# A change to a kernel

A Trainium2 kernel in Tile. Each change is traced through the code before it is run; then its result is given, and at the end why.

## The inputs

From the reference program:

~~~python
D_MODEL = 1024
BATCH = 1
SEQ = 512
DEPTH = 1
MEM_LEN = 256
CONV_W = D_MODEL
CONV_K = 3
SB_HEADS = 8
SB_HEAD_DIM = 128
SB_W = SB_HEADS * SB_HEAD_DIM
Q_BLOCK = 128
X_HEADS = 4
X_HEAD_DIM = D_MODEL // X_HEADS
D_FF = 2816
RMS_EPS = 1e-6
PROJ_SIZES = (CONV_W, CONV_W, CONV_W, SB_W, SB_W, SB_W, D_MODEL, D_MODEL)
kernel_name = 'hybrid_conv_stickbreak_macaron_layer'
_drawn_inputs = setup_inputs
def setup_inputs(seed: int = 0) -> dict:
    key = jax.random.key(seed)
    ks = jax.random.split(key, 21)
    f32 = jnp.float32
    def dense(k, shape):
        return jax.random.normal(k, shape, f32) * (shape[0] ** -0.5)
    def gain(k):
        return 1.0 + 0.01 * jax.random.normal(k, (D_MODEL,), f32)
    return {
        'x': jax.random.normal(ks[0], (BATCH, SEQ, D_MODEL), f32),
        'mem': jax.random.normal(ks[1], (BATCH, MEM_LEN, D_MODEL), f32),
        'g_ffn1': gain(ks[2]),
        'w_ffn1_gu': dense(ks[3], (D_MODEL, 2 * D_FF)),
        'w_ffn1_down': dense(ks[4], (D_FF, D_MODEL)),
        'g_mix': gain(ks[5]),
        'w_in': dense(ks[6], (D_MODEL, sum(PROJ_SIZES))),
        'b_gate': 0.01 * jax.random.normal(ks[7], (2 * D_MODEL,), f32),
        'conv_w': jax.random.normal(ks[8], (CONV_K, CONV_W), f32) * (CONV_K ** -0.5),
        'w_conv_out': dense(ks[9], (CONV_W, D_MODEL)),
        'w_attn_out': dense(ks[10], (SB_W, D_MODEL)),
        'w_o': dense(ks[11], (D_MODEL, D_MODEL)),
        'g_cross': gain(ks[12]),
        'g_mem': gain(ks[13]),
        'w_cq': dense(ks[14], (D_MODEL, D_MODEL)),
        'w_ckv': dense(ks[15], (D_MODEL, 2 * D_MODEL)),
        'w_co': dense(ks[16], (D_MODEL, D_MODEL)),
        'g_ffn2': gain(ks[17]),
        'w_ffn2_gu': dense(ks[18], (D_MODEL, 2 * D_FF)),
        'w_ffn2_down': dense(ks[19], (D_FF, D_MODEL)),
        'g_final': gain(ks[20]),
    }
def setup_inputs(seed=0):
    import zlib
    import numpy as np
    out = dict(_drawn_inputs(seed))
    spreads = {}
    factors = {'g_ffn1': 8.0,
     'g_mix': 6.147,
     'b_gate': 33.378,
     'g_cross': 64.0,
     'g_mem': 64.0,
     'g_ffn2': 64.0,
     'g_final': 34.837}
    for name, (base, spread) in spreads.items():
        noise = np.random.default_rng([zlib.crc32(name.encode()), seed]).standard_normal(out[name].shape)
        drawn = base * np.exp(spread * noise) if base else spread * noise
        out[name] = __import__('jax').numpy.asarray(drawn.astype(out[name].dtype))
    for name, factor in factors.items():
        out[name] = (out[name] * factor).astype(out[name].dtype)
    return out
~~~

## The kernel

This version passes the check below. Lines that stand in the diff are not repeated here, as marked.

~~~python
from contextlib import ExitStack
import concourse.bass as bass
import concourse.tile as tile
from concourse import mybir
from concourse._compat import with_exitstack
from concourse.masks import make_identity
F32 = mybir.dt.float32
F32R = mybir.dt.float32r
I32 = mybir.dt.int32
AF = mybir.ActivationFunctionType
ALU = mybir.AluOpType
AX = mybir.AxisListType
P = 128
S = 512
D = 1024
KC = D // P
M = 256
FF = 2816
FC = FF // P
HEADS = 8
XH = 4
EPS = 1e-6
G_FFN1, G_MIX, G_CROSS, G_MEM, G_FFN2, G_FINAL = (8 * i for i in range(6))
# ... lines 24 to 38 stand in the diff
        return f"{base}{names[base]}"
    def act_tile(dt=F32, shape=(P, S)):
# ... lines 41 to 46 stand in the diff
        return cst[:, base + i:base + i + 1]
    ident = cpool.tile([P, P], F32, name="ident")
# ... lines 49 to 67 stand in the diff
        else:
            nc.scalar.activation(hi, src, AF.Copy, scale=scale)
    def split_lo(lo, src, hi, scale=None):
        if scale is None:
            nc.vector.tensor_tensor(out=lo, in0=src, in1=hi.bitcast(F32), op=ALU.subtract)
# ... lines 73 to 141 stand in the diff
                nc.tensor.matmul(ps[:, t:t + 1], self.acc[:, t * P:(t + 1) * P], ones[:, 0:1],
                                 start=True, stop=True)
            v = spool.tile([P, nt], F32, tag="nv", name=nm("nv"))
            nc.vector.tensor_scalar(out=v, in0=ps[:, :nt], scalar1=1.0 / D, scalar2=EPS, op0=ALU.mult, op1=ALU.add)
            yi = spool.tile([P, nt], I32, tag="nyi", name=nm("nyi"))
            nc.vector.tensor_scalar(out=yi, in0=v.bitcast(I32), scalar1=1, scalar2=None,
                                    op0=ALU.logical_shift_right)
            y0 = spool.tile([P, nt], I32, tag="ny0", name=nm("ny0"))
            nc.vector.tensor_scalar(out=y0, in0=yi, scalar1=-1.0, scalar2=float(0x5F3759DF),
                                    op0=ALU.mult, op1=ALU.add)
            y = y0.bitcast(F32)
            for _ in range(3):
                a = spool.tile([P, nt], F32, tag="na", name=nm("na"))
# ... lines 155 to 282 stand in the diff
                                       op0=ALU.mult, op1=ALU.add)
# ... lines 284 to 411 stand in the diff
    return np.ascontiguousarray(w.reshape(2, 4, P, n, 512).transpose(3, 0, 2, 1, 4).reshape(n, 2, P, 2048))
def kernel(**inputs):
    import numpy as np
    import concourse.bacc as bacc
    from concourse.bass_utils import run_bass_kernel_spmd
    i = {k: np.asarray(v) for k, v in inputs.items()}
    cb, cc, cx, q, k, v, gc, gs = (i["w_in"][:, D * n:D * (n + 1)] for n in range(8))
    def chan(a):
        return a.reshape(-1, P).T
    consts = np.concatenate(
        [chan(i[n]) for n in ("g_ffn1", "g_mix", "g_cross", "g_mem", "g_ffn2", "g_final", "b_gate")]
# ... lines 423 to 445 stand in the diff
    for name, a in arrays.items():
        a = np.ascontiguousarray(a)
        feed[f"in_{name}"] = a
        args.append(nc.dram_tensor(f"in_{name}", a.shape, mybir.dt.from_np(a.dtype), kind="ExternalInput").ap())
    args.append(nc.dram_tensor("out_t", (KC, P, S), F32, kind="ExternalOutput").ap())
    with tile.TileContext(nc) as tc:
        layer_kernel(tc, *args)
    r = run_bass_kernel_spmd(nc, [feed], core_ids=[0])
    return np.ascontiguousarray(r.results[0]["out_t"].reshape(D, S).T).reshape(1, S, D)
~~~

## The check

Each version is built for the chip and then run in the instruction-level simulator with its race detector on. The run must end, and the outputs must be finite and agree with the reference within bounds. A version can fail by a data race, a semaphore race, a deadlock, NaN or inf, wrong values, a read of memory that it has not written, or a refusal by the build. The simulator fills memory that was never written with NaN and refuses most reads of bytes that still belong to an earlier tile. Tile gives a tile its slot at its first write; tiles of one tag take their slots in the order in which the code first writes them, while other ready work may be reordered; a deadlock over slots is found when the kernel is built. The race detector takes semaphore waits and drains, with what follows from them, as order. Queue order serves between TensorE's matmuls and transposes, except in the row-tile case below; on another engine it does not order a compute instruction's write after an earlier compute instruction's read, whatever the distance. It also counts as data races, when nothing orders them, two engines on one PSUM bank and 32-partition quadrant, reads included; two matmuls from different row tiles of one tiling mode into one bank and quadrant; and two Pool instructions in which different Q7 cores both read or both write the same 16 partitions, the cores being counted from each operand's start partition. A wait on an engine's compute instruction covers its earlier compute instructions. Most reads of SBUF or PSUM bytes last written under another tensor's name are refused, padding included.

## Change 1, to the kernel above

~~~diff
--- before.py
+++ after.py
@@ -24,15 +24,17 @@
 B_GC, B_GS = 48, 56
 CW = 64
 NCONST = 88
+DOWN = ((0, 8), (8, 7), (15, 7))
+AHEAD = 2
 @with_exitstack
 def layer_kernel(ctx, tc, xt, memt, consts, w_gu1, w_dn1, w_qk, w_v, w_cx, w_cb, w_gate,
                  w_mix, w_o, w_ck, w_cv, w_cq, w_co, w_gu2, w_dn2, out):
     nc = tc.nc
     cpool = ctx.enter_context(tc.tile_pool(name="cpool", bufs=1))
     wpool = ctx.enter_context(tc.tile_pool(name="wpool", bufs=3))
-    apool = ctx.enter_context(tc.tile_pool(name="apool", bufs=66))
+    apool = ctx.enter_context(tc.tile_pool(name="apool", bufs=68))
     spool = ctx.enter_context(tc.tile_pool(name="spool", bufs=4))
-    psum = ctx.enter_context(tc.tile_pool(name="psum", bufs=8, space=bass.MemoryType.PSUM))
+    psum = ctx.enter_context(tc.tile_pool(name="psum", bufs=5, space=bass.MemoryType.PSUM))
     names = {}
     def nm(base):
         names[base] = names.get(base, 0) + 1
@@ -41,6 +43,8 @@
         return apool.tile(list(shape), dt, tag="A", name=nm("a"))
     def bank(shape=(P, S)):
         return psum.tile(list(shape), F32, tag="ps", name=nm("ps"))
+    def zbank():
+        return psum.tile([P, S], F32, tag="z", name=nm("z"), bufs=3)
     cst = cpool.tile([P, NCONST], F32, name="cst")
     nc.scalar.dma_start(out=cst, in_=consts)
     def col(base, i):
@@ -49,19 +53,24 @@
     make_identity(nc, ident)
     ones = cpool.tile([P, P], F32, name="ones")
     nc.gpsimd.memset(ones, 1.0)
+    fence = cpool.tile([P, S], F32, name="fence")
+    nc.gpsimd.memset(fence, 1.0)
+    nc.gpsimd.affine_select(out=fence[:, :P], in_=fence[:, :P], pattern=[[1, P]], compare_op=ALU.is_gt,
+                            fill=0.0, base=0, channel_multiplier=-1)
+    nc.gpsimd.affine_select(out=fence[:, 2 * P:], in_=fence[:, 2 * P:], pattern=[[1, 2 * P]],
+                            compare_op=ALU.is_gt, fill=0.0, base=-P, channel_multiplier=-1)
+    ceil = cpool.tile([P, S], F32, name="ceil")
     negones = cpool.tile([P, P], F32R, name="negones")
-    nc.vector.tensor_scalar(out=negones, in0=ones, scalar1=-1.0, scalar2=None, op0=ALU.mult)
-    tri = cpool.tile([P, P], F32, name="tri")
-    nc.gpsimd.affine_select(out=tri, in_=ones, pattern=[[-1, P]], compare_op=ALU.is_ge, fill=0.0,
-                            base=0, channel_multiplier=1)
     negtri = cpool.tile([P, P], F32R, name="negtri")
-    nc.vector.tensor_scalar(out=negtri, in0=tri, scalar1=-1.0, scalar2=None, op0=ALU.mult)
-    causal = cpool.tile([P, 2 * P], F32, name="causal")
-    nc.gpsimd.memset(causal, 1.0)
-    nc.gpsimd.affine_select(out=causal, in_=causal, pattern=[[1, 2 * P]], compare_op=ALU.is_gt, fill=0.0,
-                            base=-P, channel_multiplier=-1)
-    ceil = cpool.tile([P, 2 * P], F32, name="ceil")
-    nc.vector.tensor_scalar(out=ceil, in0=causal, scalar1=1.0e4, scalar2=-1.0e4, op0=ALU.mult, op1=ALU.add)
+    def late_constants():
+        tri = act_tile(F32, (P, P))
+        nc.gpsimd.affine_select(out=tri, in_=ones, pattern=[[-1, P]], compare_op=ALU.is_ge, fill=0.0,
+                                base=0, channel_multiplier=1)
+        nc.vector.tensor_scalar(out=negones, in0=ones, scalar1=-1.0, scalar2=None, op0=ALU.mult)
+        nc.vector.tensor_scalar(out=negtri, in0=tri, scalar1=-1.0, scalar2=None, op0=ALU.mult)
+        nc.vector.tensor_scalar(out=ceil, in0=fence, scalar1=1.0e4, scalar2=-1.0e4, op0=ALU.mult, op1=ALU.add)
+    def mul(out_, a, b):
+        nc.vector.tensor_tensor(out=out_, in0=a, in1=b, op=ALU.mult)
     def split_hi(hi, src, scale=None):
         if scale is None:
             nc.scalar.activation(hi, src, AF.Copy)
@@ -73,69 +82,115 @@
         else:
             nc.vector.scalar_tensor_tensor(out=lo, in0=src, scalar=scale, in1=hi.bitcast(F32),
                                            op0=ALU.mult, op1=ALU.subtract)
-    def split(src, scale=None, shape=(P, S)):
-        hi = act_tile(F32R, shape)
-        lo = act_tile(F32R, shape)
+    def split(src, scale=None):
+        hi = act_tile(F32R)
+        lo = act_tile(F32R)
         split_hi(hi, src, scale)
         split_lo(lo, src, hi, scale)
         return hi, lo
-    def weights(src, nk, width, pieces=1):
-        n = nk * width
-        raw = wpool.tile([P, 2048], F32, tag="raw", name=nm("raw"), bufs=2)
-        cut = [n * i // pieces for i in range(pieces + 1)]
-        for a, b in zip(cut, cut[1:]):
-            nc.sync.dma_start(out=raw[:, a:b], in_=src[:, a:b])
-        per = 1024 // width
-        k = 0
-        while k < nk:
-            m = min(per, nk - k)
-            hi = wpool.tile([P, 1024], F32R, tag="whi", name=nm("whi"))
-            lo = wpool.tile([P, 1024], F32R, tag="wlo", name=nm("wlo"))
-            part = raw[:, k * width:(k + m) * width]
-            split_hi(hi[:, :m * width], part)
-            split_lo(lo[:, :m * width], part, hi[:, :m * width])
-            yield (hi[:, :m * width].rearrange("p (k c) -> p k c", c=width),
-                   lo[:, :m * width].rearrange("p (k c) -> p k c", c=width), k, m)
-            k += m
+    def split_narrow(src, scale=None):
+        t = act_tile(F32R)
+        hi, lo = t[:, :M], t[:, M:]
+        split_hi(hi, src, scale)
+        split_lo(lo, src, hi, scale)
+        return hi, lo
     def mm3(ps, wh, wl, xh, xl, first, last):
         nc.tensor.matmul(ps, wh, xh, start=first, stop=False)
         nc.tensor.matmul(ps, wh, xl, start=False, stop=False)
         nc.tensor.matmul(ps, wl, xh, start=False, stop=last)
-    def pair(src, xs, nk=KC, ps=None, k0=0, ktot=None, n=S, pieces=1):
-        ktot = nk if ktot is None else ktot
-        ps = [bank((P, n)), bank((P, n))] if ps is None else ps
-        for hi, lo, a, m in weights(src, nk, 256, pieces):
-            for j in range(2):
-                for k in range(m):
-                    xh, xl = xs[k0 + a + k]
-                    c = slice(j * P, (j + 1) * P)
-                    mm3(ps[j], hi[:, k, c], lo[:, k, c], xh, xl, k0 + a + k == 0, k0 + a + k == ktot - 1)
-        return ps
-    def rows(src, xs, ntok):
-        ps = [bank() for _ in range(ntok)]
-        for q in range(2):
-            for hi, lo, a, m in weights(src[q], 4, 512):
+    prog = []
+    def step(fn, block=None, half=0, width=P):
+        prog.append((fn, block, half, width))
+    def run():
+        order = [n for n, s in enumerate(prog) if s[1] is not None]
+        blocks = []
+        for n in order:
+            if not any(b is prog[n][1] for b in blocks):
+                blocks.append(prog[n][1])
+        raws, parts = [], {}
+        def load():
+            block = blocks[len(raws)]
+            raw = wpool.tile([P, 2048], F32, tag="raw", name=nm("raw"), bufs=2)
+            nc.sync.dma_start(out=raw[:, :block.shape[-1]], in_=block)
+            raws.append(raw)
+        def prepare(n):
+            _, block, half, width = prog[n]
+            at = next(i for i, b in enumerate(blocks) if b is block)
+            while len(raws) < min(at + 2, len(blocks)):
+                load()
+            m = block.shape[-1] // 2
+            hi = wpool.tile([P, 1024], F32R, tag="whi", name=nm("whi"))
+            lo = wpool.tile([P, 1024], F32R, tag="wlo", name=nm("wlo"))
+            src = raws[at][:, half * m:(half + 1) * m]
+            split_hi(hi[:, :m], src)
+            split_lo(lo[:, :m], src, hi[:, :m])
+            parts[n] = tuple(t[:, :m].rearrange("p (k c) -> p k c", c=width) for t in (hi, lo))
+        ready = used = 0
+        for n, (fn, block, _, _) in enumerate(prog):
+            want = 0 if n == 0 else used + 1 if block is None else used + 1 + AHEAD
+            while ready < min(want, len(order)):
+                prepare(order[ready])
+                ready += 1
+            if block is None:
+                fn()
+            else:
+                fn(*parts.pop(n))
+                used += 1
+    held = []
+    def evacuate(fn):
+        if held:
+            held.append(fn)
+        else:
+            fn()
+    def hold():
+        held.append(None)
+    def release():
+        fns = held[1:]
+        held.clear()
+        for fn in fns:
+            fn()
+    def tile_step(block, half, xs, evac, n=S, k0=0, ktot=KC, box=None):
+        box = {} if box is None else box
+        def fn(hi, lo):
+            nk = hi.shape[1]
+            if k0 == 0:
+                box["ps"] = bank((P, n))
+            ps = box["ps"]
+            for k in range(nk):
+                mm3(ps, hi[:, k, :], lo[:, k, :], *xs[k0 + k], k0 + k == 0, k0 + k == ktot - 1)
+            if k0 + nk == ktot:
+                evacuate(lambda: evac(ps))
+        step(fn, block, half)
+    def rows_steps(blocks, xs, ntok, evac):
+        ps = {}
+        blocks = [blocks[0], blocks[1]]
+        for q in range(4):
+            def fn(hi, lo, q=q):
                 for t in range(ntok):
-                    for k in range(m):
-                        kk = 4 * q + a + k
+                    if q == 0:
+                        ps[t] = bank()
+                    c = slice(t * P, (t + 1) * P)
+                    for k in range(2):
+                        kk = 2 * q + k
                         xh, xl = xs[kk]
-                        c = slice(t * P, (t + 1) * P)
                         nc.tensor.matmul(ps[t], xh[:, c], hi[:, k, :], start=kk == 0, stop=False)
                         nc.tensor.matmul(ps[t], xh[:, c], lo[:, k, :], start=False, stop=False)
                         nc.tensor.matmul(ps[t], xl[:, c], hi[:, k, :], start=False, stop=kk == KC - 1)
-        return ps
+                    if q == 3:
+                        evacuate(lambda t=t: evac(t, ps[t]))
+            step(fn, blocks[q // 2], q % 2, 512)
     class Norm:
         def __init__(self, n=S):
             self.n, self.acc = n, None
         def add(self, h):
             if self.acc is None:
-                self.acc = spool.tile([P, self.n], F32, tag=f"acc{self.n}", name=nm("acc"), bufs=1)
+                self.acc = spool.tile([P, S], F32, tag="acc", name=nm("acc"), bufs=2)[:, :self.n]
                 nc.scalar.activation(self.acc, h, AF.Square)
             else:
-                sq = spool.tile([P, self.n], F32, tag=f"sq{self.n}", name=nm("sq"), bufs=1)
+                sq = act_tile()[:, :self.n]
                 nc.scalar.activation(sq, h, AF.Square)
                 nc.vector.tensor_tensor(out=self.acc, in0=self.acc, in1=sq, op=ALU.add)
-        def finish(self):
+        def reduce(self):
             nt = self.n // P
             ps = bank((P, 4))
             for t in range(nt):
@@ -155,128 +210,187 @@
                 nc.vector.scalar_tensor_tensor(out=a, in0=y, scalar=-0.5, in1=y, op0=ALU.mult, op1=ALU.mult)
                 b = spool.tile([P, nt], F32, tag="nb", name=nm("nb"))
                 nc.vector.tensor_tensor(out=b, in0=a, in1=v, op=ALU.mult)
-                y2 = spool.tile([P, nt], F32, tag="ny", name=nm("ny"))
+                y2 = spool.tile([P, nt], F32, tag="ny", name=nm("ny"), bufs=8)
                 nc.vector.scalar_tensor_tensor(out=y2, in0=b, scalar=1.5, in1=y, op0=ALU.add, op1=ALU.mult)
                 y = y2
             self.cols = y
+            self.dg = act_tile()[:, :self.n]
+            for t in range(nt):
+                nc.vector.tensor_scalar(out=self.dg[:, t * P:(t + 1) * P], in0=ident, scalar1=y[:, t:t + 1],
+                                        scalar2=None, op0=ALU.mult)
+        def spread(self):
             ps = bank((P, self.n))
-            for t in range(nt):
-                dg = spool.tile([P, P], F32, tag="dg", name=nm("dg"), bufs=2)
-                nc.vector.tensor_scalar(out=dg, in0=ident, scalar1=y[:, t:t + 1], scalar2=None, op0=ALU.mult)
-                nc.tensor.matmul(ps[:, t * P:(t + 1) * P], ones, dg, start=True, stop=True)
-            self.row = spool.tile([P, self.n], F32, tag=f"row{self.n}", name=nm("row"), bufs=1)
+            for t in range(self.n // P):
+                c = slice(t * P, (t + 1) * P)
+                nc.tensor.matmul(ps[:, c], ones, self.dg[:, c], start=True, stop=True)
+            self.row = spool.tile([P, S], F32, tag="row", name=nm("row"), bufs=2)[:, :self.n]
             nc.vector.tensor_copy(out=self.row, in_=ps)
-            return self
-    def mul(out_, a, b):
-        nc.vector.tensor_tensor(out=out_, in0=a, in1=b, op=ALU.mult)
-    def ffn(xs, r, w_gu, w_dn, h, first=False):
-        a = []
+        def spread_and_release(self):
+            self.spread()
+            release()
+    def ffn(xs, r, w_gu, w_dn, evac, lead=None):
+        a, gate = [], {}
+        def gated(ps):
+            g = act_tile()
+            mul(g, ps, r.row)
+            nc.scalar.activation(g, g, AF.Silu)
+            gate["g"] = g
+        def up(ps):
+            u = act_tile()
+            mul(u, ps, r.row)
+            mul(u, u, gate["g"])
+            a.append(split(u))
+        evacs = gated, up
+        n = 0
         for i in range(FC):
-            pg, pu = pair(w_gu[i], xs, pieces=4 if (first and i == 0) else 1)
-            g = act_tile()
-            mul(g, pg, r.row)
-            sg = act_tile()
-            nc.scalar.activation(sg, g, AF.Silu)
-            u = act_tile()
-            mul(u, pu, r.row)
-            act = act_tile()
-            mul(act, u, sg)
-            a.append(split(act))
+            block = w_gu[i]
+            if i == 0 and lead is not None:
+                lead(block, evacs)
+                continue
+            for j in range(2):
+                tile_step(block, j, xs, evacs[j])
+                n += 1
+                if n == 1:
+                    step(r.reduce)
+                if n == 2:
+                    step(r.spread_and_release)
         for i in range(KC // 2):
+            boxes = {}, {}
+            off = 0
+            for k0, nk in DOWN:
+                block = w_dn[i][:, off:off + nk * 256]
+                off += nk * 256
+                for j in range(2):
+                    tile_step(block, j, a, lambda ps, m=2 * i + j: evac(m, ps), k0=k0, ktot=FC, box=boxes[j])
+    h = [cpool.tile([P, S], F32, name=f"h{k}") for k in range(KC)]
+    x1, r1 = [], Norm()
+    def lead(block, evacs):
+        src = block.rearrange("p (j k c) -> p j k c", j=2, c=P)
+        def fn():
+            hold()
+            raw = wpool.tile([P, 2, KC, P], F32, tag="raw", name=nm("raw"), bufs=2)
+            hi = [wpool.tile([P, KC, P], F32R, tag="whi", name=nm("whi")) for _ in range(2)]
+            lo = [wpool.tile([P, KC, P], F32R, tag="wlo", name=nm("wlo")) for _ in range(2)]
             ps = [bank(), bank()]
-            for k0, nk in ((0, 8), (8, 7), (15, 7)):
-                pair(w_dn[i][:, k0 * 256:(k0 + nk) * 256], a, nk=nk, ps=ps, k0=k0, ktot=FC)
+            for k in range(KC):
+                nc.scalar.dma_start(out=h[k], in_=xt[k])
+                nc.sync.dma_start(out=raw[:, :, k, :], in_=src[:, :, k, :])
+            for k in range(KC):
+                x1.append(split(h[k], col(G_FFN1, k)))
+                for j in range(2):
+                    split_hi(hi[j][:, k, :], raw[:, j, k, :])
+                    split_lo(lo[j][:, k, :], raw[:, j, k, :], hi[j][:, k, :])
+                for j in range(2):
+                    mm3(ps[j], hi[j][:, k, :], lo[j][:, k, :], *x1[k], k == 0, k == KC - 1)
             for j in range(2):
-                m = 2 * i + j
-                nc.vector.scalar_tensor_tensor(out=h[m], in0=ps[j], scalar=0.5, in1=h[m],
-                                               op0=ALU.mult, op1=ALU.add)
-                yield m
-    h, xs = [], []
-    r = Norm()
-    for k in range(KC):
-        t = cpool.tile([P, S], F32, name=f"h{k}")
-        nc.sync.dma_start(out=t, in_=xt[k])
-        h.append(t)
-        xs.append(split(t, col(G_FFN1, k)))
-    for k in range(KC):
-        r.add(h[k])
-    r.finish()
+                evacuate(lambda j=j: evacs[j](ps[j]))
+        step(fn)
+        def squares():
+            for k in range(KC):
+                r1.add(h[k])
+        step(squares)
     xm, rm = [], Norm()
-    for m in ffn(xs, r, w_gu1, w_dn1, h, first=True):
+    def after_ffn1(m, ps):
+        nc.vector.scalar_tensor_tensor(out=h[m], in0=ps, scalar=0.5, in1=h[m], op0=ALU.mult, op1=ALU.add)
         xm.append(split(h[m], col(G_MIX, m)))
         rm.add(h[m])
-    rm.finish()
-    row2 = spool.tile([P, S], F32, tag="row2", name="row2", bufs=1)
-    mul(row2, rm.row, rm.row)
+    ffn(x1, r1, w_gu1, w_dn1, after_ffn1, lead)
+    row2 = cpool.tile([P, S], F32, name="row2")
+    qk = {}
+    def ev_q(hd, ps):
+        f = act_tile()
+        nc.vector.scalar_tensor_tensor(out=f, in0=ps, scalar=float(P) ** -0.5, in1=rm.row,
+                                       op0=ALU.mult, op1=ALU.mult)
+        qk["q", hd] = split(f)
+    def ev_k(hd, ps):
+        f = act_tile()
+        mul(f, ps, rm.row)
+        qk["k", hd] = split(f)
+    qk_blocks = [w_qk[hd] for hd in range(HEADS)]
+    def q_step(hd):
+        tile_step(qk_blocks[hd], 0, xm, lambda ps: ev_q(hd, ps))
+    def k_step(hd):
+        tile_step(qk_blocks[hd], 1, xm, lambda ps: ev_k(hd, ps))
     vs = {}
     def values(half):
-        ps = rows(w_v[half], xm, 4)
-        for t in range(4):
-            vs[half, t] = split(ps[t], rm.cols[:, t:t + 1])
-    def attention(hd):
-        pq, pk = pair(w_qk[hd], xm)
-        qf = act_tile()
-        nc.vector.scalar_tensor_tensor(out=qf, in0=pq, scalar=float(P) ** -0.5, in1=rm.row,
-                                       op0=ALU.mult, op1=ALU.mult)
-        qh, ql = split(qf)
-        kf = act_tile()
-        mul(kf, pk, rm.row)
-        kh, kl = split(kf)
-        z, sp = {}, {}
-        for j in range(3, -1, -1):
-            c0 = min(j * P, 2 * P)
-            w = S - c0
-            z[j] = bank()
-            cs = slice(c0, S)
-            mm3(z[j][:, cs], kh[:, j * P:(j + 1) * P], kl[:, j * P:(j + 1) * P], qh[:, cs], ql[:, cs], True, True)
-            t = act_tile()
-            nc.scalar.activation(t[:, cs], z[j][:, cs], AF.Abs)
-            nc.scalar.activation(t[:, cs], t[:, cs], AF.Exp, scale=-1.0)
-            nc.scalar.activation(t[:, cs], t[:, cs], AF.Ln, bias=1.0)
-            nc.vector.scalar_tensor_tensor(out=t[:, cs], in0=z[j][:, cs], scalar=0.0, in1=t[:, cs],
+        def ev(t, ps):
+            vs[half, t] = split(ps, rm.cols[:, t:t + 1])
+        rows_steps(w_v[half], xm, 4, ev)
+    places = {0: (0, slice(0, S), slice(0, S)), 1: (1, slice(P, S), slice(P, S)),
+              2: (2, slice(0, 256), slice(256, S)), 3: (2, slice(256, S), slice(256, S))}
+    spans = {0: slice(0, S), 1: slice(P, S), 2: slice(0, S)}
+    fenced = {0: slice(0, P), 1: slice(P, 2 * P), 2: slice(0, S)}
+    fences = {0: slice(0, P), 1: slice(0, P), 2: slice(0, S)}
+    zs, sps, ys, yc = {}, {}, [], []
+    def scores(hd):
+        qh, ql = qk.pop(("q", hd))
+        kh, kl = qk.pop(("k", hd))
+        z = zs[hd] = {b: zbank() for b in (2, 1, 0)}
+        for j in (3, 2, 1, 0):
+            b, c, cq = places[j]
+            ck = slice(j * P, (j + 1) * P)
+            mm3(z[b][:, c], kh[:, ck], kl[:, ck], qh[:, cq], ql[:, cq], True, True)
+        t = {b: act_tile() for b in z}
+        for b in (2, 1, 0):
+            c = spans[b]
+            nc.scalar.activation(t[b][:, c], z[b][:, c], AF.Abs)
+            nc.scalar.activation(t[b][:, c], t[b][:, c], AF.Exp, scale=-1.0)
+        for b in (2, 1, 0):
+            c = spans[b]
+            nc.scalar.activation(t[b][:, c], t[b][:, c], AF.Ln, bias=1.0)
+            nc.vector.scalar_tensor_tensor(out=t[b][:, c], in0=z[b][:, c], scalar=0.0, in1=t[b][:, c],
                                            op0=ALU.max, op1=ALU.add)
-            m0 = P if j < 3 else 0
-            dc = slice(c0, c0 + 2 * P - m0)
-            mul(t[:, dc], t[:, dc], causal[:, m0:])
-            sp[j] = act_tile(F32R), act_tile(F32R), t
-            split_hi(sp[j][0][:, cs], t[:, cs])
-            split_lo(sp[j][1][:, cs], t[:, cs], sp[j][0][:, cs])
+            f = fenced[b]
+            mul(t[b][:, f], t[b][:, f], fence[:, fences[b]])
+        sp = sps[hd] = {}
+        for b in (2, 1, 0):
+            c = spans[b]
+            sp[b] = act_tile(F32R), act_tile(F32R), t[b]
+            split_hi(sp[b][0][:, c], t[b][:, c])
+            split_lo(sp[b][1][:, c], t[b][:, c], sp[b][0][:, c])
+    av = {}
+    def sticks(hd):
+        z, sp = zs.pop(hd), sps.pop(hd)
+        for b in (2, 1, 0):
+            for j in ((3, 2) if b == 2 else (b,)):
+                _, _, cq = places[j]
+                for i in range(3, j - 1, -1):
+                    bi, ci, cqi = places[i]
+                    co = slice(cqi.start - cq.start + places[j][1].start, places[j][1].stop)
+                    lhs = negtri if i == j else negones
+                    for part in range(2):
+                        nc.tensor.matmul(z[b][:, co], lhs, sp[bi][part][:, ci], start=False,
+                                         stop=i == j and part == 1, skip_group_check=True)
+            f = fenced[b]
+            nc.vector.tensor_tensor(out=z[b][:, f], in0=z[b][:, f], in1=ceil[:, fences[b]], op=ALU.min)
+            c = spans[b]
+            t = sp[b][2]
+            nc.scalar.activation(t[:, c], z[b][:, c], AF.Exp)
+            a = act_tile(F32R), act_tile(F32R)
+            split_hi(a[0][:, c], t[:, c])
+            split_lo(a[1][:, c], t[:, c], a[0][:, c])
+            av[hd, b] = a
+    def gather(hd, late):
         y = bank()
         for j in range(4):
-            c0 = min(j * P, 2 * P)
-            cs = slice(c0, S)
-            for i in range(3, j - 1, -1):
-                ci = slice(min(i * P, 2 * P), S)
-                lhs = negtri if i == j else negones
-                nc.tensor.matmul(z[j][:, ci], lhs, sp[i][0][:, ci], start=False, stop=False,
-                                 skip_group_check=True)
-                nc.tensor.matmul(z[j][:, ci], lhs, sp[i][1][:, ci], start=False, stop=i == j,
-                                 skip_group_check=True)
-            t = sp[j][2]
-            m0 = P if j < 3 else 0
-            d1 = c0 + 2 * P - m0
-            dc = slice(c0, d1)
-            nc.vector.tensor_tensor(out=t[:, dc], in0=z[j][:, dc], in1=ceil[:, m0:], op=ALU.min)
-            a = act_tile()
-            nc.scalar.activation(a[:, dc], t[:, dc], AF.Exp)
-            if d1 < S:
-                nc.scalar.activation(a[:, d1:], z[j][:, d1:], AF.Exp)
-            ah, al = act_tile(F32R), act_tile(F32R)
-            split_hi(ah[:, cs], a[:, cs])
-            split_lo(al[:, cs], a[:, cs], ah[:, cs])
+            b, c, cq = places[j]
+            ah, al = av[hd, b]
             vh, vl = vs[hd // 4, j]
             vc = slice((hd % 4) * P, (hd % 4 + 1) * P)
-            mm3(y[:, cs], vh[:, vc], vl[:, vc], ah[:, cs], al[:, cs], j == 0, j == 3)
-        yf = act_tile()
-        nc.scalar.activation(yf, y, AF.Copy)
-        return yf
-    cbs = {}
-    def conv(c):
-        pc, px = pair(w_cx[c], xm)
-        t = act_tile()
-        mul(t, pc, row2)
-        p = act_tile()
-        mul(p, px, t)
+            mm3(y[:, cq], vh[:, vc], vl[:, vc], ah[:, c], al[:, c], j == 0, j == 3)
+        if late:
+            f = act_tile()
+            nc.scalar.activation(f, y, AF.Copy)
+            ys.append(f)
+        else:
+            ys.append(split(y))
+    cv = {}
+    def ev_cc(ps):
+        cv["t"] = act_tile()
+        mul(cv["t"], ps, row2)
+    def ev_cx(c, ps):
+        p = cv["t"]
+        mul(p, ps, p)
         s = act_tile()
         nc.vector.tensor_scalar(out=s, in0=p, scalar1=col(CW, 16 + c), scalar2=None, op0=ALU.mult)
         nc.vector.scalar_tensor_tensor(out=s[:, 1:], in0=p[:, :S - 1], scalar=col(CW, 8 + c), in1=s[:, 1:],
@@ -284,128 +398,220 @@
         nc.vector.scalar_tensor_tensor(out=s[:, 2:], in0=p[:, :S - 2], scalar=col(CW, c), in1=s[:, 2:],
                                        op0=ALU.mult, op1=ALU.add)
         mul(s, s, rm.row)
-        if c % 2 == 0:
-            cbs[0], cbs[1] = pair(w_cb[c // 2], xm)
-            cb1 = act_tile()
-            nc.scalar.activation(cb1, cbs[1], AF.Copy)
-            cbs[1] = cb1
-        mul(s, cbs[c % 2], s)
-        return s
-    ys, yc = [], []
+        cv["s"] = s
+    def ev_cb(late, ps):
+        s = cv["s"]
+        mul(s, ps, s)
+        yc.append(s if late else split(s))
+    gates = {}
+    def ev_gate(m, j, ps, sig=True):
+        t = act_tile()
+        mul(t, ps, rm.row)
+        gates[m, j] = t
+        if sig:
+            sigmoid(m, j)
+    def sigmoid(m, j):
+        nc.scalar.activation(gates[m, j], gates[m, j], AF.Sigmoid, bias=col((B_GC, B_GS)[j], m))
+    gate_blocks = [w_gate[m] for m in range(KC)]
+    def gate_step(m, j, sig=True):
+        tile_step(gate_blocks[m], j, xm, lambda ps: ev_gate(m, j, ps, sig))
+    LATE = 5
+    step(hold)
+    q_step(0)
+    step(rm.reduce)
+    k_step(0)
+    step(rm.spread_and_release)
+    step(late_constants)
+    step(lambda: mul(row2, rm.row, rm.row))
+    values(0)
+    cb_blocks = [w_cb[i] for i in range(KC // 2)]
     for hd in range(HEADS):
-        if hd % 4 == 0:
-            values(hd // 4)
-        ys.append(attention(hd))
-        yc.append(conv(hd))
-    ys = [split(t) for t in ys]
-    yc = [split(t) for t in yc]
+        late = hd < LATE
+        step(lambda hd=hd: scores(hd))
+        if hd < HEADS - 1:
+            q_step(hd + 1)
+            k_step(hd + 1)
+        else:
+            gate_step(0, 0, False)
+            gate_step(0, 1, False)
+        step(lambda hd=hd: sticks(hd))
+        cx = w_cx[hd]
+        tile_step(cx, 0, xm, ev_cc)
+        tile_step(cx, 1, xm, lambda ps, hd=hd: ev_cx(hd, ps))
+        step(lambda hd=hd, late=late: gather(hd, late))
+        tile_step(cb_blocks[hd // 2], hd % 2, xm, lambda ps, late=late: ev_cb(late, ps))
+        if hd == 3:
+            values(1)
+    step(lambda: (sigmoid(0, 0), sigmoid(0, 1)))
+    def split_late(i):
+        for lst in (ys, yc):
+            lst[i] = split(lst[i])
+    for m in range(1, KC):
+        gate_step(m, 0)
+        gate_step(m, 1)
+        if m - 1 < LATE:
+            step(lambda i=m - 1: split_late(i))
     mg = []
+    def ev_conv_out(m, ps):
+        mul(gates[m, 0], gates[m, 0], ps)
+    def ev_attn_out(m, ps):
+        g, f = gates.pop((m, 1)), gates.pop((m, 0))
+        mul(g, g, ps)
+        nc.vector.tensor_tensor(out=f, in0=f, in1=g, op=ALU.add)
+        mg.append(split(f))
     for m in range(KC):
-        pgs = pair(w_gate[m], xm)
-        gates = []
-        for ps, b in zip(pgs, (B_GC, B_GS)):
-            t = act_tile()
-            mul(t, ps, rm.row)
-            nc.scalar.activation(t, t, AF.Sigmoid, bias=col(b, m))
-            gates.append(t)
-        pm = [bank(), bank()]
-        for hi, lo, a, n in weights(w_mix[m], KC, 256):
-            for j, src in enumerate((yc, ys)):
-                for k in range(n):
-                    c = slice(j * P, (j + 1) * P)
-                    mm3(pm[j], hi[:, k, c], lo[:, k, c], *src[a + k], a + k == 0, a + k == KC - 1)
-        for g, ps in zip(gates, pm):
-            mul(g, g, ps)
-        f = act_tile()
-        nc.vector.tensor_tensor(out=f, in0=gates[0], in1=gates[1], op=ALU.add)
-        mg.append(split(f))
+        block = w_mix[m]
+        tile_step(block, 0, yc, lambda ps, m=m: ev_conv_out(m, ps))
+        tile_step(block, 1, ys, lambda ps, m=m: ev_attn_out(m, ps))
     xc, rc = [], Norm()
+    def after_mixer(m, ps):
+        nc.vector.tensor_tensor(out=h[m], in0=ps, in1=h[m], op=ALU.add)
+        xc.append(split(h[m], col(G_CROSS, m)))
+        rc.add(h[m])
+    mx, rmem = [], Norm(M)
+    def load_mem():
+        t = wpool.tile([P, KC, M], F32, tag="raw", name=nm("raw"), bufs=2)
+        nc.sync.dma_start(out=t, in_=memt.rearrange("p (k c) -> p k c", c=M))
+        mx.append(t)
+    def split_mem():
+        t = mx.pop()
+        for k in range(KC):
+            mx.append(split_narrow(t[:, k, :], col(G_MEM, k)))
+            rmem.add(t[:, k, :])
     for i in range(KC // 2):
-        for j, ps in enumerate(pair(w_o[i], mg)):
-            m = 2 * i + j
-            nc.vector.tensor_tensor(out=h[m], in0=ps, in1=h[m], op=ALU.add)
-            xc.append(split(h[m], col(G_CROSS, m)))
-            rc.add(h[m])
-    rc.finish()
-    mx, rmem = [], Norm(M)
-    for k in range(KC):
-        t = act_tile(F32, (P, M))
-        nc.sync.dma_start(out=t, in_=memt[k])
-        mx.append(split(t, col(G_MEM, k), (P, M)))
-        rmem.add(t)
-    rmem.finish()
-    kts = []
+        block = w_o[i]
+        for j in range(2):
+            tile_step(block, j, mg, lambda ps, m=2 * i + j: after_mixer(m, ps))
+            if i == 0 and j == 0:
+                step(load_mem)
+            if i == 1 and j == 0:
+                step(split_mem)
+    step(rmem.reduce)
+    step(hold)
+    kts, vm = [], {}
+    scl = {}
+    def scales():
+        rc.reduce()
+        for name, f in (("pos", float(M) ** -0.5), ("neg", -float(M) ** -0.5)):
+            scl[name] = spool.tile([P, 4], F32, tag=name, name=name, bufs=1)
+            nc.vector.tensor_scalar(out=scl[name], in0=rc.cols, scalar1=f, scalar2=None, op0=ALU.mult)
+    def ev_ck(ps):
+        f = act_tile()[:, :M]
+        mul(f, ps, rmem.row)
+        kts.append(split_narrow(f))
     for u in range(XH):
-        for ps in pair(w_ck[u], mx, n=M):
-            f = act_tile(F32, (P, M))
-            mul(f, ps, rmem.row)
-            kts.append(split(f, shape=(P, M)))
-    vm = {}
-    for half in range(2):
-        for t, ps in enumerate(rows(w_cv[half], mx, 2)):
-            vm[half, t] = split(ps, rmem.cols[:, t:t + 1])
-    rs = spool.tile([P, 4], F32, tag="rs", name="rs", bufs=1)
-    nc.vector.tensor_scalar(out=rs, in0=rc.cols, scalar1=float(M) ** -0.5, scalar2=None, op0=ALU.mult)
-    nrs = spool.tile([P, 4], F32, tag="nrs", name="nrs", bufs=1)
-    nc.vector.tensor_scalar(out=nrs, in0=rc.cols, scalar1=-float(M) ** -0.5, scalar2=None, op0=ALU.mult)
-    os_ = []
-    for hd in range(XH):
-        q = [split(ps) for ps in pair(w_cq[hd], xc)]
-        pt = [bank(), bank()]
+        block = w_ck[u]
+        for j in range(2):
+            tile_step(block, j, mx, ev_ck, n=M)
+            if u == 0 and j == 0:
+                step(rmem.spread_and_release)
+            if u == 1 and j == 0:
+                step(scales)
+    cq, es, pts, os_ = {}, {}, {}, [None] * KC
+    def ev_cq(c, ps):
+        cq[c] = split(ps)
+    cq_blocks = [w_cq[u] for u in range(XH)]
+    def cq_steps(hd):
+        for j in range(2):
+            tile_step(cq_blocks[hd], j, xc, lambda ps, c=2 * hd + j: ev_cq(c, ps))
+    def softmax(hd):
         for t in range(4):
+            if t % 2 == 0:
+                two = zbank()
+                e2 = act_tile()
+            half = slice((t % 2) * M, (t % 2 + 1) * M)
             tc_ = slice(t * P, (t + 1) * P)
-            sc = bank((P, M))
+            sc = two[:, half]
             for c in range(2):
-                kh, kl = kts[2 * hd + c]
-                mm3(sc, q[c][0][:, tc_], q[c][1][:, tc_], kh, kl, c == 0, c == 1)
+                qh, ql = cq[2 * hd + c]
+                mm3(sc, qh[:, tc_], ql[:, tc_], *kts[2 * hd + c], c == 0, c == 1)
             mxt = spool.tile([P, 1], F32, tag="mxt", name=nm("mxt"))
             nc.vector.reduce_max(out=mxt, in_=sc, axis=AX.X)
             nb = spool.tile([P, 1], F32, tag="nb1", name=nm("nb1"))
-            mul(nb, mxt, nrs[:, t:t + 1])
-            e = act_tile(F32, (P, M))
+            mul(nb, mxt, scl["neg"][:, t:t + 1])
+            e = e2[:, half]
             sm = spool.tile([P, 1], F32, tag="sm", name=nm("sm"))
-            nc.scalar.activation(e, sc, AF.Exp, bias=nb, scale=rs[:, t:t + 1], accum_out=sm)
+            nc.scalar.activation(e, sc, AF.Exp, bias=nb, scale=scl["pos"][:, t:t + 1], accum_out=sm)
             rec = spool.tile([P, 1], F32, tag="rec", name=nm("rec"))
             nc.vector.reciprocal(out=rec, in_=sm)
             nc.vector.tensor_scalar(out=e, in0=e, scalar1=rec, scalar2=None, op0=ALU.mult)
+            es[hd, t] = e
+    def turn(hd):
+        pt = [bank(), bank()]
+        for t in range(4):
             for mc in range(2):
-                nc.tensor.transpose(out=pt[mc][:, tc_], in_=e[:, mc * P:(mc + 1) * P], identity=ident)
-        ptx = [split(ps) for ps in pt]
+                nc.tensor.transpose(out=pt[mc][:, t * P:(t + 1) * P], in_=es[hd, t][:, mc * P:(mc + 1) * P],
+                                    identity=ident)
+        pts[hd] = [split(ps) for ps in pt]
+    def mix(hd):
         for c in range(2):
             po = bank()
+            dcol = hd * 2 + c
+            vc = slice((dcol % 4) * P, (dcol % 4 + 1) * P)
             for mc in range(2):
-                dcol = hd * 2 + c
                 vh, vl = vm[dcol // 4, mc]
-                vc = slice((dcol % 4) * P, (dcol % 4 + 1) * P)
-                mm3(po, vh[:, vc], vl[:, vc], *ptx[mc], mc == 0, mc == 1)
-            os_.append(split(po))
+                mm3(po, vh[:, vc], vl[:, vc], *pts[hd][mc], mc == 0, mc == 1)
+            os_[dcol] = split(po)
+    def cross_values(half):
+        def ev(t, ps):
+            vm[half, t] = split(ps, rmem.cols[:, t:t + 1])
+        rows_steps(w_cv[half], mx, 2, ev)
+    cq_steps(0)
+    cq_steps(1)
+    step(lambda: softmax(0))
+    cross_values(0)
+    step(lambda: turn(0))
+    step(lambda: softmax(1))
+    cq_steps(2)
+    step(lambda: mix(0))
+    step(lambda: turn(1))
+    step(lambda: softmax(2))
+    cq_steps(3)
+    step(lambda: mix(1))
+    step(lambda: turn(2))
+    step(lambda: softmax(3))
+    cross_values(1)
+    step(lambda: turn(3))
+    step(lambda: mix(2))
+    step(lambda: mix(3))
     xf, rf = [], Norm()
+    def after_cross(m, ps):
+        nc.vector.tensor_tensor(out=h[m], in0=ps, in1=h[m], op=ALU.add)
+        xf.append(split(h[m], col(G_FFN2, m)))
+        rf.add(h[m])
     for i in range(KC // 2):
-        for j, ps in enumerate(pair(w_co[i], os_)):
-            m = 2 * i + j
-            nc.vector.tensor_tensor(out=h[m], in0=ps, in1=h[m], op=ALU.add)
-            xf.append(split(h[m], col(G_FFN2, m)))
-            rf.add(h[m])
-    rf.finish()
+        block = w_co[i]
+        for j in range(2):
+            tile_step(block, j, os_, lambda ps, m=2 * i + j: after_cross(m, ps))
     ro = Norm()
-    for m in ffn(xf, rf, w_gu2, w_dn2, h):
+    def after_ffn2(m, ps):
+        nc.vector.scalar_tensor_tensor(out=h[m], in0=ps, scalar=0.5, in1=h[m], op0=ALU.mult, op1=ALU.add)
         ro.add(h[m])
-    ro.finish()
-    for m in range(KC):
-        o = act_tile()
-        nc.vector.scalar_tensor_tensor(out=o, in0=h[m], scalar=col(G_FINAL, m), in1=ro.row,
-                                       op0=ALU.mult, op1=ALU.mult)
-        nc.sync.dma_start(out=out[m], in_=o)
-def _blocks(w, cols):
+    step(hold)
+    ffn(xf, rf, w_gu2, w_dn2, after_ffn2)
+    def final():
+        ro.reduce()
+        ro.spread()
+        for m in range(KC):
+            o = act_tile()
+            nc.vector.scalar_tensor_tensor(out=o, in0=h[m], scalar=col(G_FINAL, m), in1=ro.row,
+                                           op0=ALU.mult, op1=ALU.mult)
+            nc.sync.dma_start(out=out[m], in_=o)
+    step(final)
+    run()
+def _tiles(w):
     import numpy as np
     k, n = w.shape
     return np.ascontiguousarray(
-        w.reshape(k // P, P, n // cols, cols).transpose(2, 1, 0, 3).reshape(n // cols, P, -1))
+        w.reshape(k // P, P, n // 256, 2, P).transpose(2, 1, 3, 0, 4).reshape(n // 256, P, -1))
 def _paired(a, b):
     import numpy as np
     k, n = a.shape
-    both = np.stack([w.reshape(k // P, P, n // P, P).transpose(2, 1, 0, 3) for w in (a, b)], axis=3)
+    both = np.stack([w.reshape(k // P, P, n // P, P).transpose(2, 1, 0, 3) for w in (a, b)], axis=2)
     return np.ascontiguousarray(both.reshape(n // P, P, -1))
+def _grouped(w):
+    import numpy as np
+    return np.ascontiguousarray(np.concatenate([_tiles(w[a * P:(a + n) * P]) for a, n in DOWN], axis=2))
 def _halves(w):
     import numpy as np
     n = w.shape[1] // 512
@@ -423,23 +629,23 @@
         + [chan(i["conv_w"])], axis=1)
     arrays = {
         "xt": i["x"][0].T.reshape(KC, P, S),
-        "memt": i["mem"][0].T.reshape(KC, P, M),
+        "memt": i["mem"][0].T.reshape(KC, P, M).transpose(1, 0, 2).reshape(P, KC * M),
         "consts": consts,
         "w_gu1": _paired(i["w_ffn1_gu"][:, :FF], i["w_ffn1_gu"][:, FF:]),
-        "w_dn1": _blocks(i["w_ffn1_down"], 256),
+        "w_dn1": _grouped(i["w_ffn1_down"]),
         "w_qk": _paired(q, k),
         "w_v": _halves(v),
         "w_cx": _paired(cc, cx),
-        "w_cb": _blocks(cb, 256),
+        "w_cb": _tiles(cb),
         "w_gate": _paired(gc, gs),
         "w_mix": _paired(i["w_conv_out"], i["w_attn_out"]),
-        "w_o": _blocks(i["w_o"], 256),
-        "w_ck": _blocks(i["w_ckv"][:, :D], 256),
+        "w_o": _tiles(i["w_o"]),
+        "w_ck": _tiles(i["w_ckv"][:, :D]),
         "w_cv": _halves(i["w_ckv"][:, D:]),
-        "w_cq": _blocks(i["w_cq"], 256),
-        "w_co": _blocks(i["w_co"], 256),
+        "w_cq": _tiles(i["w_cq"]),
+        "w_co": _tiles(i["w_co"]),
         "w_gu2": _paired(i["w_ffn2_gu"][:, :FF], i["w_ffn2_gu"][:, FF:]),
-        "w_dn2": _blocks(i["w_ffn2_down"], 256),
+        "w_dn2": _grouped(i["w_ffn2_down"]),
     }
     nc = bacc.Bacc("TRN2", target_bir_lowering=False, num_devices=1)
     feed, args = {}, []
~~~

### Trace

1. The diff in order.
 - Pools: `apool` goes from 66 to 68 buffers; `psum` goes from 8 to 5, with a new tag "z" of 3 banks from `zbank()`.
 - Constants: `fence` and `ceil` are `[P, S]`; `causal` goes, `tri` moves into `apool`, and the rest moves into `late_constants`.
 - `weights`, `pair` and `rows` become `step`, `run`, `tile_step` and `rows_steps`, with a two-half layout and lookahead; `hold` and `release` queue evacuations.
 - `Norm`: `acc` and `row` are `[P, S]` with bufs=2, squares and diagonals move to `apool`, and `ny` has bufs=8.
 - `ffn` gains a lead step.
 - Attention: keys 3 and 2 share one z bank; `sticks` and `gather` are separate steps.
 - Conv, gates, mixer, cross attention and final are recast as steps; `row2` moves to `cpool`.
 - Host: `_tiles`, `_grouped`, `_paired` on axis 2, and a re-laid `memt`.

2. PSUM count. Tag "ps" has 5 banks and "z" has 3, together 8 of 8. In the lead, two held banks plus the first tile make 3, `reduce` takes a 4th and ends, and the second tile is the next. `spread` then finds 4 held banks and one free once `reduce` has been read. `release` runs right after. `values(0)` takes 4. Each head takes exactly 3 z banks, and the next head's `scores` comes after `sticks` has read them. No cycle over banks.

3. Weight slots. `prepare(n+2)` comes before `fn(n)`, so `whi` holds n, n+1 and n+2 in 3 slots, and n+2 waits only for n-1. For raw, block b+1 takes the slot of b-1. `load_mem` comes after tile w_o0/j0 with w_o1 and w_o2 loaded. It takes w_o1's slot, whose second half is split just afterwards and does not depend on mem. w_o3 and w_ck0 then take w_o2's slot and mem's slot as these are freed, mem's after `split_mem`. That order makes progress.

4. `apool` liveness. At the end of the gate/up loop, 16 (`x1`) + 44 (`a`) + 2 = 62. In the down projection, 44 + 16 plus transients is about 62. Head 7 in `sticks`: `xm` 16, `vs` 16, `ys` 9, `yc` 9, gates 2, t and sp up to 9, and `av` up to 4 before sp can go, about 65. After the gates, 16 + 16 + 32 = 64. All stay below 68, so slots produce no deadlock.

5. Layout. `_tiles` and `_paired` give (j, k, c), so half j is 1024 wide for K=8 and 896 for the 7-chunk groups. `rearrange("p (k c) -> p k c")` matches both. `_halves` gives 4 k-chunks of 512, and `half` takes 2 of them, with `kk = 2 * q + k`. The offsets in `ffn` are 0, 2048 and 3840, equal to the concatenated groups. `memt` as (P, KC*M) matches `load_mem`. These indices are right.

6. Fences. Key block 3 sits in columns 256:512 of bank 2, with queries 256+c and keys 384+p. The condition is c-p-128>0, which is `base=-P`. Block 2 sits in 0:256 with c>p, and columns 128:256 stay 1. Blocks 0 and 1 use `fence[:, :P]`. `ceil` is written by `late_constants` before `scores(0)`. These agree.

7. Do two score groups in one bank keep each other's written-bits? `places` puts j=3 at `z[2][:, 256:512]` and j=2 at `z[2][:, 0:256]`. `scores` runs j=3 first with `mm3(..., True, True)`, which sets bits on 256:512. Then j=2 runs with start=True. By the Trainium skill's page on PSUM, such a matmul clears the bits of the whole 2 KiB bank in the written quadrants, leaving the data. After it, bits are set on 0:256 only.

8. `sticks` on that bank. For b=2, j=3, i=3, `co` starts at 256-256+256 = 256, so it is 256:512. Part 0 has `start=False`, finds clear bits and overwrites; part 1 adds. The score z for key block 3 is lost, and exp sees only the negative triangle sum. `skip_group_check=True` silences the group check. For j=2, `co` is 0:256 with bits set, and it adds correctly. Blocks 1 and 0 have banks of their own. The loss is finite and touches queries 385..511 on every head, with a mixer gain near 6: wrong values, if the kernel gets to run.

9. Other shared banks. In `softmax`, each half of `two` completes its group (c=0, c=1) before the next start clears bits, and nothing accumulates there later. `spread` and `turn` write only complete single pieces. In `gather`, j=0 covers all 512 columns with start=True and the rest add.

10. SBUF bytes per partition, since the pools grew and all five stay open together.
 - `apool`: 68 × 2048 = 139264.
 - `wpool`: raw 2 × 8192 = 16384; `whi` and `wlo` 2 × 3 × 4096 = 24576; together 40960. Running total 180224.
 - `cpool`: `cst` 352, `ident`, `ones`, `negones` and `negtri` 2048, `fence` and `ceil` 4096, `h` 16384, `row2` 2048, giving 24928. Running total 205152.
 - `spool`: `acc` 2 × 2048 and `row` 2 × 2048 = 8192. Running total 213344.
 - Small tags at 32 bytes each: nv, nyi, ny0, na, nb 640, ny 256, mxt, nb1, sm, rec 512, pos and neg 64, giving 1472. Total 214816.

11. The limit. The Trainium skill's page on SBUF gives 224 KiB active less 16 KiB of descriptor scratch, about 208 KiB = 212992. The total exceeds it by 1824 bytes, and the large tiles alone exceed it by 352. The same sum for the earlier version: 66 × 2048 = 135168, `wpool` 40960, `cpool` 21344, `spool` 12288 plus about 1344, giving 211104. That fits with 1888 to spare, less than one more 2048-byte buffer, so the limit agrees with the passing code. The change adds 4096 in `apool` and 3584 in `cpool`, and saves about 4 KiB in `spool`.

12. Ranking. The space overrun is settled when pools are laid out, before anything executes, and is independent of schedule. The cleared bits of step 8 are equally certain but appear only in a run. The forecast is a refusal by the build for lack of SBUF; should the allocator's true limit lie a little higher, wrong values would follow.

Verdict before the run: the build refuses it (chance of passing: 3 in 100).

### Result

The version was refused by the build.

~~~text
ValueError: Not enough space for pool "spool" with 9.4375 kb per partition, max_allocated=0 in MemoryType.SB. There was 7.5 kb per partition left
  Pool allocated at kernel.py:36
  line 658, in kernel: layer_kernel(tc, *args)
~~~

## Trying a fix

Steps 10 and 11 found it: `spool` asks 9.4375 kb, the 8192 + 1472 bytes of step 10; 7.5 kb remain, so 1984 bytes are missing. A second `row` buffer is 2048, and no two rows overlap in use. Step 8's lost score is mended too.

~~~diff
--- before.py
+++ after.py
@@ -224,5 +224,5 @@
                 c = slice(t * P, (t + 1) * P)
                 nc.tensor.matmul(ps[:, c], ones, self.dg[:, c], start=True, stop=True)
-            self.row = spool.tile([P, S], F32, tag="row", name=nm("row"), bufs=2)[:, :self.n]
+            self.row = spool.tile([P, S], F32, tag="row", name=nm("row"), bufs=1)[:, :self.n]
             nc.vector.tensor_copy(out=self.row, in_=ps)
         def spread_and_release(self):
@@ -327,8 +327,9 @@
         kh, kl = qk.pop(("k", hd))
         z = zs[hd] = {b: zbank() for b in (2, 1, 0)}
+        nc.tensor.matmul(z[2], fence[:, 2 * P:3 * P], fence, start=True, stop=False)
         for j in (3, 2, 1, 0):
             b, c, cq = places[j]
             ck = slice(j * P, (j + 1) * P)
-            mm3(z[b][:, c], kh[:, ck], kl[:, ck], qh[:, cq], ql[:, cq], True, True)
+            mm3(z[b][:, c], kh[:, ck], kl[:, ck], qh[:, cq], ql[:, cq], b != 2, j != 3)
         t = {b: act_tile() for b in z}
         for b in (2, 1, 0):
~~~

`spool` falls to 7.4375 kb, 64 bytes under the space left. Each row's last reader precedes the next `spread`, so one buffer cannot deadlock. `fence[:, 2 * P:3 * P]` is all zero, so the added matmul writes zeros over bank 2 and sets every bit; both score groups and `sticks` then add. Main risks: an F32 matmul opening an F32R group, and an `apool` deadlock, though the count peaks near 65 of 68. Chance of passing: 77 in 100.

The patched version passed the check.

The pass confirms that the pools now fit and that one `row` buffer builds without a deadlock over slots; no chip was used. The patch cures the fault for the check, giving up any overlap of a new row with the old row's readers. The zero matmul, one per head, was not tested alone, so what it mends is argued from steps 7 and 8; by them, a start on the group of `j=3` only, with none on `j=2`, would also have kept the score. One `apool` buffer fewer would free as many bytes.

## Why change 1 failed

The rule, that a pool's whole size must fit in what the pools opened earlier left, is the message's. Before the change the sum of step 11, 211104, kept these lines inside the space.

The second fault's rule is the one step 7 takes from the Trainium skill's page on PSUM: a start clears the written-bits of the whole bank in the written quadrants, so of two groups open there on disjoint columns only the first matmul issued may be a start; a region zeroed beforehand also allows no start at all.

On a chip. The build refuses this version, so no program exists and nothing reaches a chip.

The trace in hindsight. The forecast was right, and steps 10 and 11 decided it.

Step 11 is off where it takes 212992 as the exact limit. The code's 205152 before `spool` plus the 7680 bytes left gives 212832, which is 160 lower. So "exceeds it by 1824 bytes" should be 1984, "by 352" should be 512, and "with 1888 to spare" should be 1728. The last is still less than one 2048-byte buffer, so the finding stands.

Step 4 is off where it counts `vs` as 16 tiles in head 7. `gather` reads `vs[hd // 4, j]`, so the 8 tiles of half 0 have their last read in `gather(3)`, and only the 8 of half 1 are live in head 7. By the step's own other counts, its 65 becomes 57. The step's conclusion that the counts stay below 68 stands.

The result settles the doubt in step 12 about the allocator's true limit. The patched version does not have the fault of steps 7 and 8: one full-width start precedes both score groups, and neither group starts again. That the failing version would give wrong values was not run.

To carry over. When a change moves tiles between pools, enlarges them or raises a `bufs` count near the limit, add up every open SBUF pool in bytes, with small tags at their padded size, and do not take the nominal 208 KiB as exact: here the limit lay 160 bytes under it.
